# A change to a kernel

A Trainium2 kernel in raw Bass. Each change is traced through the code before it is run; then its result is given, and at the end why.

## The inputs

From the reference program:

~~~python
D_MODEL = 1024
BATCH = 1
SEQ = 1024
DEPTH = 2
HEAD_DIM = 64
N_HEADS = D_MODEL // HEAD_DIM
N_HEADS_A = N_HEADS // 2
N_HEADS_B = N_HEADS - N_HEADS_A
N_HEADS_C = N_HEADS
IDX_HEADS = 16
IDX_DIM = 64
TOPK_MAX = 256
DIL_PATTERNS = ((128, 1), (512, 4), (2048, 16))
Q_BLOCK = 128
D_FF = 2816
CONV_WIDTH = 3
P_DIM = 256
ROPE_THETA = 10000.0
EPS = 1e-6
N_EVEN = (DEPTH + 1) // 2
N_ODD = DEPTH // 2
EVEN_SPLITS = (N_HEADS_A * HEAD_DIM,) * 3 + (N_HEADS_A,) + (N_HEADS_B * HEAD_DIM,) * 3 + (IDX_HEADS * IDX_DIM, IDX_DIM, IDX_HEADS)
WIN_EVEN = int(sum(EVEN_SPLITS))
WIN_ODD = 3 * N_HEADS_C * HEAD_DIM
kernel_name = "fox_dsa_dilated_hybrid_trunk"
_drawn_inputs = setup_inputs
def setup_inputs(seed: int = 0) -> dict:
    key = jax.random.key(seed)
    ks = jax.random.split(key, 24)
    f32 = jnp.float32
    nrm = lambda k, shape, sc: jax.random.normal(k, shape, f32) * sc
    gain = lambda k, shape: 1.0 + 0.05 * jax.random.normal(k, shape, f32)
    return {
        "x": nrm(ks[0], (BATCH, SEQ, D_MODEL), 1.0),
        "p": nrm(ks[1], (DEPTH, BATCH, SEQ, P_DIM), 1.0),
        "norm_mix": gain(ks[2], (DEPTH, D_MODEL)),
        "w_in_even": nrm(ks[3], (N_EVEN, D_MODEL, WIN_EVEN), D_MODEL ** -0.5),
        "b_forget": 3.0 + 0.5 * jax.random.normal(ks[4], (N_EVEN, N_HEADS_A), f32),
        "q_norm_a": gain(ks[5], (N_EVEN, HEAD_DIM)),
        "k_norm_a": gain(ks[6], (N_EVEN, HEAD_DIM)),
        "q_norm_b": gain(ks[7], (N_EVEN, HEAD_DIM)),
        "k_norm_b": gain(ks[8], (N_EVEN, HEAD_DIM)),
        "w_in_odd": nrm(ks[9], (N_ODD, D_MODEL, WIN_ODD), D_MODEL ** -0.5),
        "q_norm_c": gain(ks[10], (N_ODD, HEAD_DIM)),
        "k_norm_c": gain(ks[11], (N_ODD, HEAD_DIM)),
        "w_out": nrm(ks[12], (DEPTH, D_MODEL, D_MODEL), 0.5 * D_MODEL ** -0.5),
        "norm_ffn": gain(ks[13], (DEPTH, D_MODEL)),
        "w_gate": nrm(ks[14], (DEPTH, D_MODEL, D_FF), D_MODEL ** -0.5),
        "w_up": nrm(ks[15], (DEPTH, D_MODEL, D_FF), D_MODEL ** -0.5),
        "conv_w": nrm(ks[16], (DEPTH, CONV_WIDTH, D_FF), CONV_WIDTH ** -0.5),
        "conv_b": nrm(ks[17], (DEPTH, D_FF), 0.02),
        "w_down": nrm(ks[18], (DEPTH, D_FF, D_MODEL), 0.5 * D_FF ** -0.5),
        "norm_ple": gain(ks[19], (DEPTH, D_MODEL)),
        "w_ple_gate": nrm(ks[20], (DEPTH, D_MODEL, D_MODEL), D_MODEL ** -0.5),
        "w_ple_proj": nrm(ks[21], (DEPTH, P_DIM, D_MODEL), 0.5 * P_DIM ** -0.5),
    }
def setup_inputs(seed=0):
    import zlib
    import numpy as np
    out = dict(_drawn_inputs(seed))
    spreads = {}
    factors = {'norm_mix': 4.154,
     'q_norm_a': 8.0,
     'k_norm_a': 8.0,
     'q_norm_b': 8.0,
     'k_norm_b': 8.0,
     'q_norm_c': 8.0,
     'k_norm_c': 8.0,
     'conv_b': 6.852,
     'norm_ple': 8.0}
    for name, (base, spread) in spreads.items():
        noise = np.random.default_rng([zlib.crc32(name.encode()), seed]).standard_normal(out[name].shape)
        drawn = base * np.exp(spread * noise) if base else spread * noise
        out[name] = __import__('jax').numpy.asarray(drawn.astype(out[name].dtype))
    for name, factor in factors.items():
        out[name] = (out[name] * factor).astype(out[name].dtype)
    return out
~~~

## The kernel

This version passes the check below. Parts that the changes do not touch are left out, as marked.

~~~python
from collections import namedtuple
from contextlib import ExitStack
import numpy as np
import concourse.bass as bass
from concourse import mybir
ALU = mybir.AluOpType
ACT = mybir.ActivationFunctionType
AX_X = mybir.AxisListType.X
F32 = mybir.dt.float32
F32R = mybir.dt.float32r
BF16 = mybir.dt.bfloat16
I32 = mybir.dt.int32
P = 128
D = 1024
SEQ = 1024
NT = SEQ // P
KD = D // P
HD = 64
FF = 2816
NFB = FF // P
# ... lines 21 to 27 left out
SCALE = HD ** -0.5
QA, KA, QB, KB_, QI = (512 * n for n in range(5))
# ... lines 30 to 35 stand in the diff
def host_tables():
    half = HD // 2
# ... lines 38 to 48 left out
    square = np.stack([np.eye(P), np.triu(np.ones((P, P))), np.ones((P, P)), fold]).astype(np.float32)
# ... lines 50 to 53 left out
def mm3(pe, out, a_hi, a_lo, b_hi, b_lo, start, stop):
    pe.matmul(out, a_hi, b_lo, start=start, stop=False)
    pe.matmul(out, a_lo, b_hi, start=False, stop=False)
# ... lines 57 to 62 stand in the diff
        self.ctx.__enter__()
# ... lines 64 to 70 stand in the diff
    def sem(self, name):
        self.used.append(self.nc.alloc_semaphore(f"{self.name}_{name}"))
        return self.used[-1]
    def block(self):
        return self.ctx.enter_context(self.nc.Block())
def recycle(nc):
# ... lines 77 to 142 stand in the diff
    kc = KD // CH
    TW = 96
    half = SEQ // 2
    HALF = HD // 2
    ident = square[:, 0, :]
    with Stage(nc, name) as st:
        raw = st.sb("raw", [P, 2, kc, 512])
        w_hi = st.sb("w_hi", [P, 2, KD, 512], F32R)
        w_lo = st.sb("w_lo", [P, 2, KD, 512], F32R)
# ... lines 152 to 154 left out
        feat = st.sb("feat", [P, SEQ])
        out = st.sb("out", [P, 2, 512])
# ... lines 157 to 163 stand in the diff
        stored = [st.sem(f"stored{b}") for b in range(2)]
        tail_hi, tail_lo, feat_done, feat_copied, tok_done, tok_copied = (
            st.sem(n) for n in ("tail_hi", "tail_lo", "feat_done", "feat_copied", "tok_done", "tok_copied"))
        hi_ready, lo_ready, filled, copied, turn_step, key_step = (
            st.sem(n) for n in ("hi_ready", "lo_ready", "filled", "copied", "turn_step", "key_step"))
        block = st.block()
        @block.sync
        def _(sp):
            def load(n):
                s, c = n // CH, n % CH
                if n >= 2:
                    sp.wait_ge(lo_ready, n - 1)
                sp.dma_start(raw[:, n % 2, :, :], strips[s][c * kc * P:(c + 1) * kc * P, :]
                             .rearrange("(k p) n -> p k n", p=P)).then_inc(raw_in[n % 2], 16)
# ... lines 178 to 211 left out
            def square(t):
                act.wait_ge(x_in[t], 16)
                feed.square(act, t)
# ... lines 215 to 247 left out
            def low(n):
                pool.wait_ge(hi_ready, n + 1)
                part = (slice(None), n // CH, slice(n % CH * kc, (n % CH + 1) * kc), slice(0, 512))
                pool.tensor_tensor(w_lo[part], raw[:, n % 2, :, :], w_hi[part].bitcast(F32), ALU.subtract).then_inc(lo_ready, 1)
# ... lines 252 to 265 left out
        def _(dve):
            halves = lambda z: z.rearrange("p (h i d) -> p h i d", i=2, d=HALF)
            def scale(t):
                dve.wait_ge(x_in[t], 16)
                feed.scale(dve, t)
# ... lines 271 to 291 left out
            for u in range(NT * S):
                s, t = u // NT, u % NT
                rotate(u)
                if s == 0 and t + 2 < NT:
                    if t + 3 < NT:
                        scale(t + 3)
                    feed.rest(dve, t + 2)
                if u == 6:
# ... lines 300 to 306 stand in the diff
            dve.tensor_tensor(part[:, :, 1, :], key[:, :, 0, :], angle[:, 1, :, :], ALU.mult).then_inc(key_step, 1)
            dve.wait_ge(key_step, 2)
            dve.tensor_tensor(key, key, angle[:, 0, :, :].unsqueeze(2).to_broadcast([P, NT, 2, HALF]), ALU.mult).then_inc(key_step, 1)
            dve.wait_ge(key_step, 3)
            dve.tensor_tensor(key[:, :, 0, :], key[:, :, 0, :], part[:, :, 0, :], ALU.add).then_inc(key_step, 1)
            dve.tensor_tensor(key[:, :, 1, :], key[:, :, 1, :], part[:, :, 1, :], ALU.subtract).then_inc(key_step, 1)
# ... lines 313 to 346 left out
def projection_stage(nc, name, x, gain, hi, lo, ident, strips, proj, vsplit, stats):
    S = len(strips)
    QK = S - 2
    CH = 4
    kc = KD // CH
    G = 512 // HD
    with Stage(nc, name) as st:
        raw = st.sb("raw", [P, 2, kc, 512])
        w_hi = st.sb("w_hi", [P, 2, KD, 512], F32R)
        w_lo = st.sb("w_lo", [P, 2, KD, 512], F32R)
        out = st.sb("out", [P, 2, 512])
        vout = st.sb("vout", [P, 2, G, 2, HD], F32R)
        sq = st.sb("sq", [P, 512])
# ... lines 360 to 366 stand in the diff
        hi_ready, lo_ready, filled, copied, rounded, rest_done, squared, summed, rstd_step = (
            st.sem(n) for n in ("hi_ready", "lo_ready", "filled", "copied", "rounded", "rest_done", "squared", "summed", "rstd_step"))
# ... lines 369 to 371 left out
        def _(sp):
            def load(n):
                s, c = n // CH, n % CH
                if n >= 2:
                    sp.wait_ge(lo_ready, n - 1)
                sp.dma_start(raw[:, n % 2, :, :], strips[s][c * kc * P:(c + 1) * kc * P, :]
                             .rearrange("(k p) n -> p k n", p=P)).then_inc(raw_in[n % 2], 16)
# ... lines 379 to 438 left out
            def low(n):
                s, c = n // CH, n % CH
                pool.wait_ge(hi_ready, n + 1)
                part = (slice(None), s % 2, slice(c * kc, (c + 1) * kc), slice(0, 512))
                pool.tensor_tensor(w_lo[part], raw[:, n % 2, :, :], w_hi[part].bitcast(F32), ALU.subtract).then_inc(lo_ready, 1)
# ... lines 444 to 491 left out
        def _(pe):
            feed.turn(pe, 0)
            feed.turn(pe, 1)
            for u in range(NT * S):
# ... lines 496 to 503 left out
                for k in range(KD):
                    if t == 0 and k % kc == 0:
                        pe.wait_ge(lo_ready, CH * s + k // kc + 1)
                    mm = mm3(pe, acc[:, u % 4, :], hi[:, k, t * P:(t + 1) * P], lo[:, k, t * P:(t + 1) * P],
                             w_hi[:, s % 2, k, :], w_lo[:, s % 2, k, :], k == 0, k == KD - 1)
# ... lines 509 to 528 stand in the diff
            def load(n):
                s, c = n // CH, n % CH
                if n >= 2:
                    sp.wait_ge(lo_ready, n - 1)
                sp.dma_start(raw[:, n % 2, :, :], w[c * kc * P:(c + 1) * kc * P, s * 512:(s + 1) * 512]
                             .rearrange("(k p) n -> p k n", p=P)).then_inc(raw_in[n % 2], 16)
            for n in range(S * CH):
                load(n)
                if n and x_src is not None:
# ... lines 538 to 549 stand in the diff
                split(n)
            for t in range(2, NT):
# ... lines 552 to 564 stand in the diff
            feed.rest(dve, 1)
            for u in range(NT * S):
                s, t = u // NT, u % NT
                if s == 0 and t + 2 < NT:
                    feed.rest(dve, t + 2)
                if s == 0 and x_src is not None:
                    dve.wait_ge(x_in[t], 16)
# ... lines 572 to 577 stand in the diff
            feed.turn(pe, 1)
            for u in range(NT * S):
                s, t = u // NT, u % NT
                if u >= 4:
                    pe.wait_ge(added, u - 3)
                if s == 0:
                    feed.ready(pe, t)
                for k in range(KD):
# ... lines 586 to 595 stand in the diff
    CH = KA_ // 2
    SLOTS = 6
# ... lines 598 to 600 left out
    with Stage(nc, name) as st:
        hi = st.sb("hi", [P, KD, SLOTS * P], F32R)
        lo = st.sb("lo", [P, KD, SLOTS * P], F32R)
# ... lines 604 to 606 left out
        raw = st.sb("raw", [P, 2, 2, 512])
        w_hi = st.sb("w_hi", [P, 2, KA_, 512], F32R)
        w_lo = st.sb("w_lo", [P, 2, KA_, 512], F32R)
        sg = st.sb("sg", [P, 2, 512])
# ... lines 611 to 618 stand in the diff
            st.sem(n) for n in ("hi_ready", "lo_ready", "filled", "sig_done", "prod_done", "added", "p_turned", "p_rounded", "p_rested"))
        block = st.block()
        U = len(UNITS)
        @block.sync
        def _(sp):
            def load(n):
                s, c = n // CH, n % CH
                if n >= 2:
                    sp.wait_ge(lo_ready, n - 1)
                w, at = (w_gate, 2 * c) if c < KD // 2 else (w_proj, 2 * c - KD)
                sp.dma_start(raw[:, n % 2, :, :], w[at * P:(at + 2) * P, s * 512:(s + 1) * 512]
                             .rearrange("(k p) n -> p k n", p=P)).then_inc(raw_in[n % 2], 16)
# ... lines 631 to 683 left out
            def low(n):
                s, c = n // CH, n % CH
                pool.wait_ge(hi_ready, n + 1)
                part = w_hi[:, s, 2 * c:2 * c + 2, :]
                pool.tensor_tensor(w_lo[:, s, 2 * c:2 * c + 2, :], raw[:, n % 2, :, :], part.bitcast(F32), ALU.subtract).then_inc(lo_ready, 1)
# ... lines 689 to 808 left out
def attention_stage(nc, name, proj, vsplit, q_at, k_at, v_at, nh, rope, q_gain, k_gain, rstd, q_grp, k_grp,
# ... lines 810 to 812 left out
    ROWS, ITEMS = order.rows, order.items
# ... lines 814 to 822 left out
    AHEAD = [(g, i) for it in ITEMS for ahead, g, i in order.logits.get(it, ()) if ahead]
# ... lines 824 to 826 left out
        raw = st.sb("raw", [P, 2, 2, NT, HD])
        xn = st.sb("xn", [P, 2, NT, HD])
# ... lines 829 to 834 left out
            col = st.sb("col", [P, 2, NT])
# ... lines 836 to 859 left out
        raw_in = [st.sem(f"raw_in{b}") for b in range(2)]
        turned, rounded, drained = (st.sem(n) for n in ("turned", "rounded", "drained"))
# ... lines 862 to 887 left out
            def load(h, b):
                for i, at in enumerate((q_at, k_at)):
                    sp.dma_start(raw[:, b, i, :, :],
                                 proj[:, bass.ds(h * HD + at, HD)].rearrange("(t p) c -> p t c", p=P)).then_inc(raw_in[b], 16)
# ... lines 892 to 1110 left out
            def turn(item, b, bank):
                kind, half = item
                for k in range(4):
                    t = half * 4 + k
                    if kind == "c":
                        src = col[:, b, t:t + 1].to_broadcast([P, P])
                    else:
                        src = stage[:, b, "qk".index(kind), t, :, :].rearrange("p c d -> p (c d)")
                    mm = pe.transpose(ring[:, bank, k * P:(k + 1) * P], src, ident)
                mm.then_inc(turned, 1)
# ... lines 1121 to 1217 left out
NSEL = NT - TSEL
class FirstStrip:
    def __init__(self, st, w, mask, consts, b_forget):
        self.w, self.kc, self.consts = w, KD // 4, consts
        self.raw = st.sb("raw", [P, 4, self.kc, 512])
        self.w_hi = st.sb("w_hi", [P, KD, 512], F32R)
        self.w_lo = st.sb("w_lo", [P, KD, 512], F32R)
        self.mask = mask
        self.bias = st.sb("bias", [P, 1, 8])
        self.bits = st.sb("bits", [P, 31], I32)
        self.seen = st.sb("seen", [P, NT - TSEL])
        self.b_forget = b_forget
        self.raw_in = [st.sem(f"raw_in{c}") for c in range(4)]
        self.hi_ready, self.lo_ready, self.const_in = st.sem("hi_ready"), st.sem("lo_ready"), st.sem("const_in")
    def load_consts(self, sp):
        for dst, src in ((self.mask[:], self.consts["mask"]), (self.bits[:], self.consts["bits"]), (self.seen[:], self.consts["seen"]),
                         (self.bias[:, 0, :], self.b_forget.partition_broadcast(P))):
            sp.dma_start(dst, src).then_inc(self.const_in, 16)
    def load(self, sp, c):
        rows = slice(c * self.kc * P, (c + 1) * self.kc * P)
        sp.dma_start(self.raw[:, c, :, :], self.w[rows, :].rearrange("(k p) n -> p k n", p=P)).then_inc(self.raw_in[c], 16)
# ... lines 1239 to 1246 left out
        raw = st.sb("raw", [P, 2, NSEL, HD])
# ... lines 1248 to 1253 left out
        raw_in = [st.sem(f"raw_in{b}") for b in range(2)]
        dup_in, turned, hi_done, lo_done, s_done, relu_done, acc_done, zeroed, s_free = (
            st.sem(n) for n in ("dup_in", "turned", "hi_done", "lo_done", "s_done", "relu_done", "acc_done", "zeroed", "s_free"))
# ... lines 1257 to 1260 left out
        def heads(engine, body, closing=None):
# ... lines 1262 to 1270 left out
            def load(h, b):
                sp.dma_start(raw[:, b, :, :], proj[T0 * P:SEQ, bass.ds(h * HD + QI, HD)].rearrange("(t p) c -> p t c", p=P)).then_inc(raw_in[b], 16)
# ... lines 1273 to 1338 left out
            def turn(h, b, n):
                lo_t, hi_t = halves[n]
                if n == 0:
                    pe.wait_ge(raw_in[b], (h - b) * 8 + 16)
                pe.wait_ge(lo_done, h * 2 + (1 + n))
                pe.sem_inc(seen, 1)
                for k in range(lo_t, hi_t):
                    mm = pe.transpose(ps_t[0:HD, n, (k - lo_t) * P:(k - lo_t + 1) * P], raw[:, b, k, :], ident)
                mm.then_inc(turned, 1)
# ... lines 1348 to 1369 left out
def project_select_stage(nc, name, hi, lo, strips, proj, vsplit, room, stats, score, mask, tail, square, decay, first):
    S = len(strips)
    QK = S - 2
    G = 512 // HD
    NB = 4
    CH = 4
    kc = KD // CH
    NH = 8
    junk, above, eq = (room[:, n * SEQ:(n + 1) * SEQ] for n in range(3))
    hits = room[:, 0:SELW // 2].bitcast(BF16)
    with Stage(nc, name) as st:
        raw = first.raw
        w_hi = [first.w_hi, st.sb("w_hi", [P, KD, 512], F32R)]
        w_lo = [first.w_lo, st.sb("w_lo", [P, KD, 512], F32R)]
# ... lines 1384 to 1386 left out
        half = st.sb("half", [P, NT, G])
        f, a, lf, before = (st.sb(n, [P, NT, NH]) for n in ("f", "a", "lf", "before"))
# ... lines 1389 to 1393 left out
        ps_d = st.ps("d", [P, NT, NH])
        raw_in, hi_ready, lo_ready, const_in = first.raw_in, first.hi_ready, first.lo_ready, first.const_in
        stored = [st.sem(f"stored{b}") for b in range(2)]
        vstored = [st.sem(f"vstored{b}") for b in range(2)]
        filled, copied, taken, rest_done, rstd_step, half_ready = (
            st.sem(n) for n in ("filled", "copied", "taken", "rest_done", "rstd_step", "half_ready"))
# ... lines 1400 to 1412 left out
            def load(s, c):
                sp.wait_ge(lo_ready, CH * (s - 1) + c + 1)
                sp.dma_start(raw[:, c, :, :], strips[s][c * kc * P:(c + 1) * kc * P, :]
                             .rearrange("(k p) n -> p k n", p=P)).then_inc(raw_in[c], 16)
# ... lines 1417 to 1476 left out
            def low(s, b, c):
                pool.wait_ge(hi_ready, s * CH + (c + 1))
                part = (slice(None), slice(c * kc, (c + 1) * kc), slice(0, 512))
                pool.tensor_tensor(w_lo[b][part], raw[:, c, :, :], w_hi[b][part].bitcast(F32), ALU.subtract).then_inc(lo_ready, 1)
# ... lines 1481 to 1563 left out
        def _(pe):
            def body(s, b):
                if isinstance(s, int) and s == QK:
# ... lines 1567 to 1569 left out
                    pe.matmul(flat(ps_d), square[:, 2, :], flat(before), start=False, stop=True).then_inc(sums_done, 1)
                for t in range(NT):
                    pe.wait_ge(taken, NT * s + (t + 1))
                    for k in range(KD):
                        if t == 0 and k % kc == 0:
                            pe.wait_ge(lo_ready, s * CH + (k // kc + 1))
                        mm = mm3(pe, acc[:, t % NB, :], hi[:, k, t * P:(t + 1) * P], lo[:, k, t * P:(t + 1) * P],
                                 w_hi[b][:, k, :], w_lo[b][:, k, :], k == 0, k == KD - 1)
# ... lines 1578 to 1600 stand in the diff
        (gu_done, g_in, base_done, conv1, conv_done, gelu_done, prod_done, hi_done, lo_done, unit_free, down_done,
         added) = (st.sem(n) for n in ("gu_done", "g_in", "base_done", "conv1", "conv_done", "gelu_done", "prod_done",
                                       "hi_done", "lo_done", "unit_free", "down_done", "added"))
        block = st.block()
        @block.sync
        def _(sp):
            def load_gu(blk, b):
                for n, w in enumerate((w_gate, w_up)):
                    sp.dma_start(raw[n][:, b, :].rearrange("p (k n) -> p k n", n=P),
# ... lines 1610 to 1621 stand in the diff
                for b in range(2):
                    sp.wait_ge(w_lo_done, i * 6 + (2 * b + 2))
                    load_gu(2 * i + (b + 2), b)
                sp.wait_ge(w_lo_done, i * 6 + 6)
# ... lines 1626 to 1628 left out
        def _(act):
            def split_gu(grp, b):
                for n in range(2):
                    act.wait_ge(raw_in[n][b], grp * 16 + 16)
                    act.activation(w_hi[n][:, b, :], raw[n][:, b, :], ACT.Copy).then_inc(w_hi_done, 1)
# ... lines 1634 to 1656 left out
            def body(grp, last):
# ... lines 1658 to 1660 left out
                    if not last:
                        next_gu(grp, b)
# ... lines 1663 to 1684 stand in the diff
            next_gu(0, 0)
            for half in range(2):
# ... lines 1687 to 1694 left out
        def _(pool):
            def low(k):
# ... lines 1697 to 1710 stand in the diff
            def low(grp, k):
                n, b = (k % 2, k // 2) if k < 4 else (2, k - 4)
                dve.wait_ge(w_hi_done, grp * 6 + (k + 1))
                if isinstance(grp, int) and (grp, k) == (1, 0):
                    dve.wait_ge(w_lo_done, 6)
                dve.tensor_tensor(w_lo[n][:, b, :], raw[n][:, b, :], w_hi[n][:, b, :].bitcast(F32), ALU.subtract).then_inc(w_lo_done, 1)
# ... lines 1717 to 1740 left out
            def body(grp, last):
# ... lines 1742 to 1749 left out
                if not last:
                    for k in range(2, 6):
# ... lines 1752 to 1775 stand in the diff
            with dve.Fori(0, NG - 2) as i:
                body(i + 1, False)
            body(NG - 1, True)
        @block.tensor
        def _(pe):
            def body(grp):
                feeding = isinstance(grp, int)
                for b in range(2):
                    for half in range(2):
                        u = 4 * grp + (2 * b + half)
                        cols = slice(half * 512, half * 512 + 512)
# ... lines 1787 to 1794 stand in the diff
                                mm = mm3(pe, ps_gu[:, half, n, :], w_hi[n][:, b, k * P:(k + 1) * P], w_lo[n][:, b, k * P:(k + 1) * P],
# ... lines 1796 to 1804 stand in the diff
                        pe.wait_ge(lo_done, grp * 4 + 3)
                    if t == NT // 2:
                        pe.wait_ge(lo_done, grp * 4 + 4)
                    for n in range(2):
                        m = 2 * t + n
                        pe.wait_ge(added, grp * 16 + (m + 1))
                        for b in range(2):
                            mm = mm3(pe, ps_d[:, m % 4, :], a_hi[:, b, t * P:(t + 1) * P], a_lo[:, b, t * P:(t + 1) * P],
                                     w_hi[2][:, b, n * 512:(n + 1) * 512], w_lo[2][:, b, n * 512:(n + 1) * 512], b == 0, b == 1)
                        mm.then_inc(down_done, 1)
# ... lines 1815 to 1825 stand in the diff
def load_stage(nc, name, pairs):
    with Stage(nc, name) as st:
        moved = st.sem("moved")
        block = st.block()
        @block.sync
        def _(sp):
            for dst, src in pairs:
                sp.dma_start(dst, src).then_inc(moved, 16)
            sp.wait_ge(moved, 16 * len(pairs))
def trunk(nc, a, out):
# ... lines 1836 to 1838 left out
    Stage.used.clear()
    with Stage(nc, "k") as top:
        x = top.sb("x", [P, NT, D])
# ... lines 1842 to 1857 stand in the diff
                        lo = hs.sb("lo", [P, KD, SEQ], F32R)
                        w = a["w_in_even"][0]
                        index_projection_stage(nc, L + "qi", x, a["x"][0], square, a["c_square"].rearrange("s p c -> p s c"),
# ... lines 1861 to 1863 left out
                        with Stage(nc, L + "w") as ws:
                            first = FirstStrip(ws, w[:, HEADS_SRC[0]:HEADS_SRC[0] + 512], mask,
# ... lines 1866 to 1872 left out
                        hi = hs.sb("hi", [P, KD, SEQ], F32R)
                        lo = hs.sb("lo", [P, KD, SEQ], F32R)
# ... lines 1875 to 1878 left out
                with Stage(nc, L + "m") as ms:
                    merged = ms.sb("merged", [P, NT, D])
# ... lines 1881 to 1887 left out
                    else:
                        with Stage(nc, L + "att") as at:
                            sliding = at.sb("mask", [P, SEQ])
                            masks = [sliding[:, SEQ - (t + 1) * P:SEQ] for t in range(NT)]
                            attention_stage(nc, L + "dil", proj, vsplit, 0, 1024, 0, 16, a["c_rope"], a["q_norm_c"][0], a["k_norm_c"][0],
# ... lines 1893 to 1906 stand in the diff
            recycle(nc)
# ... lines 1908 to 1922 left out
~~~

## The check

Each version is built for the chip and then run in the instruction-level simulator with its race detector on. The run must end, and the outputs must be finite and agree with the reference within bounds. A version can fail by a data race, a semaphore race, a deadlock, NaN or inf, wrong values, a read of memory that it has not written, or a refusal by the build. The simulator fills memory that was never written with NaN and refuses most reads of bytes that still belong to an earlier tile. The race detector takes semaphore waits and drains, with what follows from them, as order. Queue order serves between TensorE's matmuls and transposes, except in the row-tile case below; on another engine it does not order a compute instruction's write after an earlier compute instruction's read, whatever the distance. It also counts as data races, when nothing orders them, two engines on one PSUM bank and 32-partition quadrant, reads included; two matmuls from different row tiles of one tiling mode into one bank and quadrant; and two Pool instructions in which different Q7 cores both read or both write the same 16 partitions, the cores being counted from each operand's start partition. A wait on an engine's compute instruction covers its earlier compute instructions. Most reads of SBUF or PSUM bytes last written under another tensor's name are refused, padding included.

## Change 1, to the kernel above

~~~diff
--- before.py
+++ after.py
@@ -30,6 +30,9 @@
 PROJW = 3072
 F_AT, KI_AT, WI_AT = 0, 8, 72
 TAILW = 88
+KB = 1024
+MERGED_AT, HI_AT, LO_AT, STRIP_AT = (32 * n * KB for n in range(4))
+EXTRA_AT, SMALL_AT = 160 * KB, 172 * KB
 INDEX_SRC = [3080, 3592]
 HEADS_SRC = [0, 512, 1544, 2056, 1024, 2568]
 ODD_VALUES = (4, 5)
@@ -57,6 +60,7 @@
     return pe.matmul(out, a_hi, b_hi, start=False, stop=stop)
 class Stage:
     used = []
+    zone = 0
     def __init__(self, nc, name):
         self.nc, self.name, self.ctx = nc, name, ExitStack()
     def __enter__(self):
@@ -64,7 +68,9 @@
         return self
     def __exit__(self, *a):
         return self.ctx.__exit__(*a)
-    def sb(self, name, shape, dt=F32):
+    def sb(self, name, shape, dt=F32, at=None):
+        if at is not None:
+            return self.nc.alloc_sbuf_tensor_at(f"{self.name}_{name}", shape, dt, offset=self.zone + at)
         return self.ctx.enter_context(self.nc.sbuf_tensor(f"{self.name}_{name}", shape, dt))
     def ps(self, name, shape, dt=F32):
         return self.ctx.enter_context(self.nc.psum_tensor(f"{self.name}_{name}", shape, dt))
@@ -77,66 +83,71 @@
     nc.clear_and_free_semaphores(list(Stage.used))
     Stage.used.clear()
     nc.all_engine_barrier()
+class Norm:
+    def __init__(self, st, xn, junk, gain, at=None):
+        self.xn, self.junk, self.g = xn, junk, gain
+        self.ss, self.half, self.rstd = (st.sb(n, [P, NT], at=None if at is None else at + 32 * i)
+                                         for i, n in enumerate(("ss", "mhalf", "rstd")))
 class Feed:
-    def __init__(self, st, src, hi, lo, banks, ident, gain=None, xn=None, junk=None, slots=NT):
-        self.src, self.hi, self.lo, self.banks, self.ident, self.gain, self.slots = src, hi, lo, banks, ident, gain, slots
-        if gain is not None:
-            self.xn = st.sb("xn", [P, 2, D]) if xn is None else xn
-            self.junk = st.sb("junk", [P, D])[:] if junk is None else junk
-            self.g = st.sb("gain", [P, D])
-            self.ss, self.half, self.rstd = (st.sb(n, [P, NT]) for n in ("ss", "mhalf", "rstd"))
+    def __init__(self, st, src, hi, lo, banks, ident, gain=None, norm=None, slot=lambda t: t, first=0, tag="f_"):
+        self.src, self.hi, self.lo, self.banks, self.ident, self.gain, self.slot = src, hi, lo, banks, ident, gain, slot
+        self.norm, self.first = norm, first
         self.gain_in, self.squared, self.mean, self.rooted, self.scaled = (
-            st.sem(n) for n in ("gain_in", "f_squared", "f_mean", "f_rooted", "f_scaled"))
-        self.turned, self.rounded, self.rested = (st.sem(n) for n in ("f_turned", "f_rounded", "f_rested"))
+            st.sem(tag + n) for n in ("gain_in", "squared", "mean", "rooted", "scaled"))
+        self.turned, self.rounded, self.rested = (st.sem(tag + n) for n in ("turned", "rounded", "rested"))
     def load(self, sp):
-        sp.dma_start(self.g[:], self.gain.partition_broadcast(P)).then_inc(self.gain_in, 16)
+        sp.dma_start(self.norm.g[:], self.gain.partition_broadcast(P)).then_inc(self.gain_in, 16)
     def square(self, act, t):
-        if t:
-            act.wait_ge(self.squared, t)
-        act.activation(self.junk, self.src[:, t, :], ACT.Square, accum_out=self.ss[:, t:t + 1]).then_inc(self.squared, 1)
+        n = t - self.first
+        if n:
+            act.wait_ge(self.squared, n)
+        act.activation(self.norm.junk, self.src[:, t, :], ACT.Square, accum_out=self.norm.ss[:, t:t + 1]).then_inc(self.squared, 1)
     def prepare(self, pool):
-        pool.memset(self.half[:], -0.5).then_inc(self.mean, 1)
+        pool.memset(self.norm.half[:], -0.5).then_inc(self.mean, 1)
         pool.wait_ge(self.mean, 1)
     def root(self, pool, t):
-        part = self.ss[:, t:t + 1]
-        pool.wait_ge(self.squared, t + 1)
+        n = t - self.first
+        part = self.norm.ss[:, t:t + 1]
+        pool.wait_ge(self.squared, n + 1)
         pool.tensor_scalar(part, part, 1.0 / D, EPS, ALU.mult, ALU.add).then_inc(self.mean, 1)
-        pool.wait_ge(self.mean, t + 2)
-        pool.tensor_tensor(self.rstd[:, t:t + 1], part, self.half[:, t:t + 1], ALU.pow).then_inc(self.rooted, 1)
+        pool.wait_ge(self.mean, n + 2)
+        pool.tensor_tensor(self.norm.rstd[:, t:t + 1], part, self.norm.half[:, t:t + 1], ALU.pow).then_inc(self.rooted, 1)
     def scale(self, dve, t):
+        n = t - self.first
         if t == 0:
             dve.wait_ge(self.gain_in, 16)
-        if t >= 2:
-            dve.wait_ge(self.turned, 2 * (t - 1))
-        dve.wait_ge(self.rooted, t + 1)
-        dve.scalar_tensor_tensor(self.xn[:, t % 2, :], self.src[:, t, :], self.rstd[:, t:t + 1], self.g[:],
+        if n >= 2:
+            dve.wait_ge(self.turned, 2 * (n - 1))
+        dve.wait_ge(self.rooted, n + 1)
+        dve.scalar_tensor_tensor(self.norm.xn[:, t % 2, :], self.src[:, t, :], self.norm.rstd[:, t:t + 1], self.norm.g[:],
                                  ALU.mult, ALU.mult).then_inc(self.scaled, 1)
     def turn(self, pe, t):
+        n = t - self.first
         if self.gain is not None:
-            pe.wait_ge(self.scaled, t + 1)
+            pe.wait_ge(self.scaled, n + 1)
         for h in range(2):
-            if t >= 2:
-                pe.wait_ge(self.rested, 2 * (t - 2) + h + 1)
+            if n >= 2:
+                pe.wait_ge(self.rested, 2 * (n - 2) + h + 1)
             for k in range(4):
                 col = (4 * h + k) * P
-                src = self.src[:, t, col:col + P] if self.gain is None else self.xn[:, t % 2, col:col + P]
+                src = self.src[:, t, col:col + P] if self.gain is None else self.norm.xn[:, t % 2, col:col + P]
                 mm = pe.transpose(self.banks[t % 2][h][:, k * P:(k + 1) * P], src, self.ident)
             mm.then_inc(self.turned, 1)
     def part(self, t, h):
-        at = t % self.slots * P
+        at = self.slot(t) * P
         return slice(None), slice(4 * h, 4 * h + 4), slice(at, at + P)
     def round(self, act, t):
         for h in range(2):
-            act.wait_ge(self.turned, 2 * t + h + 1)
+            act.wait_ge(self.turned, 2 * (t - self.first) + h + 1)
             act.activation(self.hi[self.part(t, h)], self.banks[t % 2][h].rearrange("p (k n) -> p k n", n=P),
                            ACT.Copy).then_inc(self.rounded, 1)
     def rest(self, dve, t):
         for h in range(2):
-            dve.wait_ge(self.rounded, 2 * t + h + 1)
+            dve.wait_ge(self.rounded, 2 * (t - self.first) + h + 1)
             dve.tensor_tensor(self.lo[self.part(t, h)], self.banks[t % 2][h].rearrange("p (k n) -> p k n", n=P),
                               self.hi[self.part(t, h)].bitcast(F32), ALU.subtract).then_inc(self.rested, 1)
     def ready(self, pe, t):
-        pe.wait_ge(self.rested, 2 * (t + 1))
+        pe.wait_ge(self.rested, 2 * (t - self.first + 1))
 def index_projection_stage(nc, name, x, x_src, square, square_src, gain, hi, lo, strips, tails, proj, at, tail, rope):
     S = len(strips)
     CH = 4
@@ -157,7 +168,8 @@
         angle = st.sb("angle", [P, 2, NT, HALF])
         acc = st.ps("acc", [P, 4, 512])
         tp = st.ps("tp", [P, 4, 512])
-        feed = Feed(st, x, hi, lo, [[tp[:, 2 * i + h, :] for h in range(2)] for i in range(2)], ident, gain, junk=feat[:])
+        norm = Norm(st, st.sb("xn", [P, 2, D]), feat[:], st.sb("gain", [P, D]))
+        feed = Feed(st, x, hi, lo, [[tp[:, 2 * i + h, :] for h in range(2)] for i in range(2)], ident, gain, norm)
         square_in, tail_in, angle_in = st.sem("square_in"), st.sem("tail_in"), st.sem("angle_in")
         x_in = [st.sem(f"x_in{t}") for t in range(NT)]
         raw_in = [st.sem(f"raw_in{b}") for b in range(2)]
@@ -300,7 +312,7 @@
                     dve.wait_ge(tail_hi, 1)
                     dve.tensor_tensor(wt_lo[:, :, 0:TAILW], raw_t[:, :, 0:TAILW], wt_hi[:, :, 0:TAILW].bitcast(F32), ALU.subtract).then_inc(tail_lo, 1)
             key = tail[:, :, KI_AT:KI_AT + HD].rearrange("p t (i d) -> p t i d", i=2)
-            part = feed.xn[:, 0, 0:NT * HD].rearrange("p (t i d) -> p t i d", i=2, d=HALF)
+            part = norm.xn[:, 0, 0:NT * HD].rearrange("p (t i d) -> p t i d", i=2, d=HALF)
             dve.wait_ge(feed.turned, 2 * NT)
             dve.wait_ge(tok_copied, 2)
             dve.tensor_tensor(part[:, :, 0, :], key[:, :, 1, :], angle[:, 1, :, :], ALU.mult).then_inc(key_step, 1)
@@ -360,7 +372,8 @@
         half = st.sb("half", [P, NT, G])
         acc = st.ps("acc", [P, 4, 512])
         tp = st.ps("tp", [P, 4, 512])
-        feed = Feed(st, x, hi, lo, [[tp[:, 2 * i + h, :] for h in range(2)] for i in range(2)], ident, gain)
+        norm = Norm(st, st.sb("xn", [P, 2, D]), st.sb("junk", [P, D])[:], st.sb("gain", [P, D]))
+        feed = Feed(st, x, hi, lo, [[tp[:, 2 * i + h, :] for h in range(2)] for i in range(2)], ident, gain, norm)
         raw_in = [st.sem(f"raw_in{b}") for b in range(2)]
         stored = [st.sem(f"stored{b}") for b in range(2)]
         vstored = [st.sem(f"vstored{b}") for b in range(2)]
@@ -509,20 +522,35 @@
                 mm.then_inc(filled, 1)
                 if s == 0 and t + 2 < NT:
                     feed.turn(pe, t + 2)
-def output_stage(nc, name, merged, hi, lo, ident, w, x, x_src=None):
+class FfnBuffers:
+    def __init__(self, st, gain, w_gate, w_up):
+        self.gain, self.sources = gain, (w_gate, w_up)
+        self.raw = [st.sb(f"raw_{n}", [P, 2, 1024], at=MERGED_AT + 8 * i * KB) for i, n in enumerate("gud")]
+        places = [STRIP_AT + n * KB for n in (0, 8, 32)]
+        self.w_hi = [st.sb(f"w_hi_{n}", [P, 2, 1024], F32R, at=at) for n, at in zip("gud", places)]
+        places = [STRIP_AT + n * KB for n in (16, 24, 40)]
+        self.w_lo = [st.sb(f"w_lo_{n}", [P, 2, 1024], F32R, at=at) for n, at in zip("gud", places)]
+        self.act_f = st.sb("act_f", [P, 2, 512], at=MERGED_AT + 28 * KB)
+        self.norm = Norm(st, self.raw[2], self.act_f[:].rearrange("p a b -> p (a b)"), st.sb("gain", [P, D], at=MERGED_AT + 24 * KB), SMALL_AT)
+def output_stage(nc, name, merged, hi, lo, ident, w, x, nxt, x_src=None):
     S = 2
     CH = 4
     kc = KD // CH
+    AHEAD = NT - 1
     with Stage(nc, name) as st:
-        raw = st.sb("raw", [P, 2, kc, 512])
-        w_hi = st.sb("w_hi", [P, S, KD, 512], F32R)
-        w_lo = st.sb("w_lo", [P, S, KD, 512], F32R)
+        raw = st.sb("raw", [P, 2, kc, 512], at=EXTRA_AT)
+        w_hi = [st.sb(f"w_hi{s}", [P, KD, 512], F32R, at=STRIP_AT + 32 * s * KB) for s in range(S)]
+        w_lo = [st.sb(f"w_lo{s}", [P, KD, 512], F32R, at=STRIP_AT + (32 * s + 16) * KB) for s in range(S)]
         acc = st.ps("acc", [P, 4, 512])
         tp = st.ps("tp", [P, 4, 512])
-        feed = Feed(st, merged, hi, lo, [[tp[:, 2 * i + h, :] for h in range(2)] for i in range(2)], ident)
+        banks = [[tp[:, 2 * i + h, :] for h in range(2)] for i in range(2)]
+        feed = Feed(st, merged, hi, lo, banks, ident)
+        nfeed = Feed(st, x, hi, lo, banks, ident, nxt.gain, nxt.norm, tag="n_")
         raw_in = [st.sem(f"raw_in{b}") for b in range(2)]
         x_in = [st.sem(f"x_in{t}") for t in range(NT)]
-        hi_ready, lo_ready, filled, added = (st.sem(n) for n in ("hi_ready", "lo_ready", "filled", "added"))
+        n_raw_in = [st.sem(f"n_raw_in{b}") for b in range(2)]
+        hi_ready, lo_ready, filled, added, n_hi_ready, n_lo_ready = (
+            st.sem(n) for n in ("hi_ready", "lo_ready", "filled", "added", "n_hi_ready", "n_lo_ready"))
         block = st.block()
         @block.sync
         def _(sp):
@@ -538,12 +566,22 @@
                     sp.dma_start(x[:, n - 1, :], x_src[(n - 1) * P:n * P, :]).then_inc(x_in[n - 1], 16)
             if x_src is not None:
                 sp.dma_start(x[:, NT - 1, :], x_src[(NT - 1) * P:NT * P, :]).then_inc(x_in[NT - 1], 16)
+            sp.wait_ge(feed.turned, 2 * NT)
+            nfeed.load(sp)
+            for b in range(2):
+                for dst, src in zip(nxt.raw, nxt.sources):
+                    sp.dma_start(dst[:, b, :].rearrange("p (k n) -> p k n", n=P),
+                                 src[:, b * P:(b + 1) * P].rearrange("(k p) n -> p k n", p=P)).then_inc(n_raw_in[b], 16)
         @block.scalar
         def _(act):
             def split(n):
                 s, c = n // CH, n % CH
                 act.wait_ge(raw_in[n % 2], 16 * (n // 2 + 1))
-                act.activation(w_hi[:, s, c * kc:(c + 1) * kc, :], raw[:, n % 2, :, :], ACT.Copy).then_inc(hi_ready, 1)
+                act.activation(w_hi[s][:, c * kc:(c + 1) * kc, :], raw[:, n % 2, :, :], ACT.Copy).then_inc(hi_ready, 1)
+            def split_next(b):
+                act.wait_ge(n_raw_in[b], 32)
+                for n in range(2):
+                    act.activation(nxt.w_hi[n][:, b, :], nxt.raw[n][:, b, :], ACT.Copy).then_inc(n_hi_ready, 1)
             feed.round(act, 0)
             feed.round(act, 1)
             for n in range(CH):
@@ -552,13 +590,30 @@
                 feed.round(act, t)
                 if t >= 4:
                     split(CH + t - 4)
+            act.wait_ge(filled, NT)
+            split_next(0)
+            split_next(1)
+            for t in range(AHEAD):
+                act.wait_ge(added, NT + t + 1)
+                nfeed.square(act, t)
+                if t:
+                    nfeed.round(act, t - 1)
+            nfeed.round(act, AHEAD - 1)
         @block.gpsimd
         def _(pool):
             for n in range(S * CH):
                 s, c = n // CH, n % CH
                 pool.wait_ge(hi_ready, n + 1)
-                part = (slice(None), s, slice(c * kc, (c + 1) * kc), slice(0, 512))
-                pool.tensor_tensor(w_lo[part], raw[:, n % 2, :, :], w_hi[part].bitcast(F32), ALU.subtract).then_inc(lo_ready, 1)
+                part = (slice(None), slice(c * kc, (c + 1) * kc), slice(0, 512))
+                pool.tensor_tensor(w_lo[s][part], raw[:, n % 2, :, :], w_hi[s][part].bitcast(F32), ALU.subtract).then_inc(lo_ready, 1)
+            nfeed.prepare(pool)
+            for k in range(4):
+                n, b = k % 2, k // 2
+                pool.wait_ge(n_hi_ready, k + 1)
+                pool.tensor_tensor(nxt.w_lo[n][:, b, :], nxt.raw[n][:, b, :], nxt.w_hi[n][:, b, :].bitcast(F32),
+                                   ALU.subtract).then_inc(n_lo_ready, 1)
+            for t in range(AHEAD):
+                nfeed.root(pool, t)
         @block.vector
         def _(dve):
             feed.rest(dve, 0)
@@ -572,6 +627,10 @@
                 cols = x[:, t, s * 512:(s + 1) * 512]
                 dve.wait_ge(filled, u + 1)
                 dve.tensor_tensor(cols, acc[:, u % 4, :], cols, ALU.add).then_inc(added, 1)
+                if s == 1 and t:
+                    nfeed.rest(dve, t - 1)
+                if s == 1 and t < AHEAD:
+                    nfeed.scale(dve, t)
         @block.tensor
         def _(pe):
             feed.turn(pe, 0)
@@ -586,10 +645,12 @@
                     if t == 0 and k % kc == 0:
                         pe.wait_ge(lo_ready, CH * s + k // kc + 1)
                     mm = mm3(pe, acc[:, u % 4, :], hi[:, k, t * P:(t + 1) * P], lo[:, k, t * P:(t + 1) * P],
-                             w_hi[:, s, k, :], w_lo[:, s, k, :], k == 0, k == KD - 1)
+                             w_hi[s][:, k, :], w_lo[s][:, k, :], k == 0, k == KD - 1)
                 mm.then_inc(filled, 1)
                 if s == 0 and t + 2 < NT:
                     feed.turn(pe, t + 2)
+                if s == 1 and t:
+                    nfeed.turn(pe, t - 1)
 def ple_stage(nc, name, x, gain, ident, p_in, w_gate, w_proj):
     KP = PD // P
     KA_ = KD + KP
@@ -611,8 +672,9 @@
         ps_g = st.ps("ps_g", [P, 2, 512])
         ps_p = st.ps("ps_p", [P, 2, 512])
         tp = st.ps("tp", [P, 4, 512])
-        feed = Feed(st, x, hi, lo, [[tp[:, 2 * i + h, :] for h in range(2)] for i in range(2)], ident, gain,
-                    junk=sg[:].rearrange("p a b -> p (a b)"), slots=SLOTS)
+        norm = Norm(st, st.sb("xn", [P, 2, D]), sg[:].rearrange("p a b -> p (a b)"), st.sb("gain", [P, D]))
+        feed = Feed(st, x, hi, lo, [[tp[:, 2 * i + h, :] for h in range(2)] for i in range(2)], ident, gain, norm,
+                    slot=lambda t: t % SLOTS)
         raw_in = [st.sem(f"raw_in{b}") for b in range(2)]
         p_in_sem = [st.sem(f"p_in{i}") for i in range(2)]
         hi_ready, lo_ready, filled, sig_done, prod_done, added, p_turned, p_rounded, p_rested = (
@@ -1578,23 +1640,20 @@
                     mm.then_inc(filled, 1)
             pe.sem_inc(taken, NB)
             strip_loop(pe, body)
-def ffn_stage(nc, name, x, gain, hi, lo, w_gate, w_up, w_down, conv_w, conv_b, ident):
+def ffn_stage(nc, name, x, buf, hi, lo, w_gate, w_up, w_down, conv_w, conv_b, ident):
     NG = NFB // 2
+    LAST = NT - 1
+    raw, w_hi, w_lo, act_f = buf.raw, buf.w_hi, buf.w_lo, buf.act_f
     with Stage(nc, name) as st:
-        cw4 = st.sb("cw4", [4 * NFB, P])
-        cw = st.sb("cw", [P, 4, 32])
-        raw = [st.sb(f"raw_{n}", [P, 2, 1024]) for n in "gud"]
-        w_hi = [st.sb(f"w_hi_{n}", [P, 2, 1024], F32R) for n in "gud"]
-        w_lo = [st.sb(f"w_lo_{n}", [P, 2, 1024], F32R) for n in "gud"]
-        g = st.sb("g", [P, SEQ + P])
-        c = st.sb("c", [P, 2, 512])
-        act_f = st.sb("act_f", [P, 2, 512])
-        a_hi = st.sb("a_hi", [P, 2, SEQ], F32R)
-        a_lo = st.sb("a_lo", [P, 2, SEQ], F32R)
+        g = st.sb("g", [P, SEQ + P], at=EXTRA_AT)
+        c = st.sb("c", [P, 2, 512], at=EXTRA_AT + 4608)
+        cw = st.sb("cw", [P, 4, 32], at=EXTRA_AT + 8704)
+        cw4 = st.sb("cw4", [4 * NFB, P], at=EXTRA_AT + 9216)
+        a_hi = st.sb("a_hi", [P, 2, SEQ], F32R, at=STRIP_AT + 48 * KB)
+        a_lo = st.sb("a_lo", [P, 2, SEQ], F32R, at=STRIP_AT + 56 * KB)
         ps_gu = st.ps("gu", [P, 2, 2, 512])
         ps_d = st.ps("d", [P, 4, 512])
-        feed = Feed(st, x, hi, lo, [[ps_d[:, 2 * i + h, :] for h in range(2)] for i in range(2)], ident, gain,
-                    xn=raw[2], junk=g[:, P:P + D])
+        feed = Feed(st, x, hi, lo, [[ps_d[:, 2 * i + h, :] for h in range(2)] for i in range(2)], ident, buf.gain, buf.norm, first=LAST)
         cw_in, cw_t, ready = st.sem("cw_in"), st.sem("cw_t"), st.sem("ready")
         raw_in = [[st.sem(f"raw_in_{n}{b}") for b in range(2)] for n in "gud"]
         w_hi_done, w_lo_done = st.sem("w_hi_done"), st.sem("w_lo_done")
@@ -1610,12 +1669,12 @@
                                  w[:, bass.ds(blk * P, P)].rearrange("(k p) n -> p k n", p=P)).then_inc(raw_in[n][b], 16)
             def load_down(blk, b):
                 sp.dma_start(raw[2][:, b, :], w_down[bass.ds(blk * P, P), :]).then_inc(raw_in[2][b], 16)
-            feed.load(sp)
-            load_gu(0, 0)
+            for n in range(2):
+                for b in range(2):
+                    sp.sem_inc(raw_in[n][b], 16)
             sp.dma_start(cw4[0:3 * NFB, :], conv_w.rearrange("c (b p) -> (c b) p", p=P)).then_inc(cw_in, 16)
             sp.dma_start(cw4[3 * NFB:4 * NFB, :], conv_b.rearrange("(b p) -> b p", p=P)).then_inc(cw_in, 16)
-            load_gu(1, 1)
-            sp.wait_ge(feed.turned, 2 * NT)
+            sp.wait_ge(feed.turned, 2)
             for b in range(2):
                 load_down(b, b)
             with sp.Fori(0, NG - 1) as i:
@@ -1663,22 +1722,11 @@
                 if not last:
                     act.wait_ge(down_done, grp * 16 + 17)
                     split_down(grp + 1)
-            for t in range(3):
-                feed.square(act, t)
-            feed.round(act, 0)
-            split_gu(0, 0)
-            feed.square(act, 3)
-            for t in range(1, 4):
-                feed.round(act, t)
-            for t in range(4, NT):
-                feed.square(act, t)
-            split_gu(0, 1)
-            feed.round(act, 4)
-            feed.round(act, 5)
-            feed.round(act, 6)
-            feed.round(act, 7)
+            act.sem_inc(w_hi_done, 4)
+            feed.square(act, LAST)
+            feed.round(act, LAST)
             act.wait_ge(ready, 2)
-            act.wait_ge(feed.squared, NT)
+            act.wait_ge(feed.squared, 1)
             unit(0, 0, 0)
             unit(0, 0, 1)
             split_down(0)
@@ -1697,14 +1745,10 @@
                 n, b = (k % 2, k // 2) if k < 4 else (2, k - 4)
                 pool.wait_ge(w_hi_done, k + 1)
                 pool.tensor_tensor(w_lo[n][:, b, :], raw[n][:, b, :], w_hi[n][:, b, :].bitcast(F32), ALU.subtract).then_inc(w_lo_done, 1)
+            pool.sem_inc(w_lo_done, 4)
             feed.prepare(pool)
-            for t in range(3):
-                feed.root(pool, t)
-            low(0)
-            low(1)
-            for t in range(3, NT):
-                feed.root(pool, t)
-            for k in range(2, 6):
+            feed.root(pool, LAST)
+            for k in range(4, 6):
                 low(k)
         @block.vector
         def _(dve):
@@ -1752,24 +1796,10 @@
                         low(grp + 1, k)
             dve.sem_inc(conv_done, 1)
             dve.memset(g[:, 0:2], 0.0).then_inc(ready, 1)
-            feed.scale(dve, 0)
-            feed.scale(dve, 1)
-            feed.rest(dve, 0)
-            feed.scale(dve, 2)
-            feed.rest(dve, 1)
-            feed.scale(dve, 3)
-            feed.rest(dve, 2)
-            feed.scale(dve, 4)
-            feed.rest(dve, 3)
+            feed.scale(dve, LAST)
             dve.wait_ge(cw_t, 1)
             dve.tensor_copy(cw[:, :, 0:NFB], ps_gu[:, 1, 1, 0:4 * NFB].rearrange("p (a b) -> p a b", b=NFB)).then_inc(ready, 1)
-            feed.scale(dve, 5)
-            feed.rest(dve, 4)
-            feed.scale(dve, 6)
-            feed.rest(dve, 5)
-            feed.scale(dve, 7)
-            feed.rest(dve, 6)
-            feed.rest(dve, 7)
+            feed.rest(dve, LAST)
             dve.wait_ge(ready, 2)
             dve.wait_ge(w_lo_done, 4)
             body(0, False)
@@ -1787,8 +1817,8 @@
                         if half == 0:
                             pe.wait_ge(w_lo_done, grp * 6 + (2 * b + 2))
                         pe.wait_ge(unit_free, u + 1)
-                        if feeding and b == 0:
-                            feed.ready(pe, 4 * half + 3)
+                        if feeding and b == 0 and half == 1:
+                            feed.ready(pe, LAST)
                             pe.wait_ge(ready, 2)
                         for n in range(2):
                             for k in range(KD):
@@ -1796,9 +1826,10 @@
                                          hi[:, k, cols], lo[:, k, cols], k == 0, k == KD - 1)
                             if n == 1:
                                 mm.then_inc(gu_done, 1)
-                            if feeding and b == 0 and half == 0:
-                                feed.turn(pe, 4 + 2 * n)
-                                feed.turn(pe, 5 + 2 * n)
+                            if feeding and b == 0 and half == 0 and n == 0:
+                                pe.wait_ge(cw_in, 32)
+                                pe.transpose(ps_gu[:, 1, 1, 0:4 * NFB], cw4[:], ident[0:4 * NFB, 0:4 * NFB]).then_inc(cw_t, 1)
+                                feed.turn(pe, LAST)
                 pe.wait_ge(w_lo_done, grp * 6 + 6)
                 for t in range(NT):
                     if t == 0:
@@ -1815,11 +1846,6 @@
             pe.sem_inc(unit_free, 2)
             pe.sem_inc(added, 4)
             pe.sem_inc(down_done, 1)
-            for t in range(3):
-                feed.turn(pe, t)
-            pe.wait_ge(cw_in, 32)
-            pe.transpose(ps_gu[:, 1, 1, 0:4 * NFB], cw4[:], ident[0:4 * NFB, 0:4 * NFB]).then_inc(cw_t, 1)
-            feed.turn(pe, 3)
             body(0)
             with pe.Fori(0, NG - 1) as i:
                 body(i + 1)
@@ -1842,16 +1868,17 @@
         square = top.sb("square", [P, 4, P])
         ident = square[:, 0, :]
         fold = square[:, 3, 0:HD]
+        stats = top.sb("stats", [P, NT, 32])
+        Stage.zone = nc.sbuf_base
         for layer in range(2):
             L = f"l{layer}"
             even = layer == 0
             with Stage(nc, L + "mix") as mix:
-                stats = mix.sb("stats", [P, NT, 32])
                 if even:
                     flat = x[:].rearrange("p t d -> p (t d)")
                     score, room = flat[:, 0:SELW], flat[:, SELW:]
-                    mask = mix.sb("mask", [P, 2 * P])
-                    decay = mix.sb("decay", [P, NT, 8])
+                    mask = mix.sb("mask", [P, 2 * P], at=SMALL_AT - 512)
+                    decay = mix.sb("decay", [P, NT, 8], at=SMALL_AT + 512)
                     with Stage(nc, L + "h") as hs:
                         tail = hs.sb("tail", [P, NT, TAILW])
                         hi = hs.sb("hi", [P, KD, SEQ], F32R)
@@ -1893,14 +1920,13 @@
                                             stats, 0, 16, masks, None, merged, 0, ident, fold, None,
                                             mask_load=(sliding[:], a["c_mask"][1]))
                     recycle(nc)
-                    hi = ms.sb("hi", [P, KD, SEQ], F32R)
-                    lo = ms.sb("lo", [P, KD, SEQ], F32R)
-                    output_stage(nc, L + "out", merged, hi, lo, ident, a["w_out"][layer], x, a["x"][0] if even else None)
-            recycle(nc)
-            with Stage(nc, L + "ffn") as hs:
-                hi = hs.sb("hi", [P, KD, SEQ], F32R)
-                lo = hs.sb("lo", [P, KD, SEQ], F32R)
-                ffn_stage(nc, L + "ff", x, a["norm_ffn"][layer], hi, lo, a["w_gate"][layer], a["w_up"][layer], a["w_down"][layer],
+            hi = top.sb(L + "hi", [P, KD, SEQ], F32R, at=HI_AT)
+            lo = top.sb(L + "lo", [P, KD, SEQ], F32R, at=LO_AT)
+            with Stage(nc, L + "ff") as fs:
+                buf = FfnBuffers(fs, a["norm_ffn"][layer], a["w_gate"][layer], a["w_up"][layer])
+                output_stage(nc, L + "out", merged, hi, lo, ident, a["w_out"][layer], x, buf, a["x"][0] if even else None)
+                recycle(nc)
+                ffn_stage(nc, L + "ff", x, buf, hi, lo, a["w_gate"][layer], a["w_up"][layer], a["w_down"][layer],
                           a["conv_w"][layer], a["conv_b"][layer], ident)
             recycle(nc)
             ple_stage(nc, L + "pg", x, a["norm_ple"][layer], ident, a["p"][layer, 0], a["w_ple_gate"][layer], a["w_ple_proj"][layer])
~~~

### Trace

1. Hunks in order.
 - Constants: fixed offsets. MERGED 0, HI 32K, LO 64K, STRIP 96K, EXTRA 160K, SMALL 172K.
 - `Stage.sb` gains `at`, an absolute placement above `zone`.
 - `Norm` is split out of `Feed`, and `Feed` gains `first`, `slot` and `tag`.
 - `index_projection_stage`, `projection_stage` and `ple_stage` pass a `Norm`.
 - `FfnBuffers` lays FFN tiles over `merged` and the strip area.
 - `output_stage` adds `nfeed` for tiles 0..6, and loads and splits the first gate/up blocks.
 - `ffn_stage` feeds only tile 7 and preloads semaphores.
 - `trunk` moves `stats` to `top`, `mask`/`decay` to fixed places, and `hi`/`lo` to fixed places.

2. Space, in bytes. `top` holds x 32768, square 2048 and stats 1024, so the zone starts at 35840 if nothing lies below. The highest tensor is `decay`, at SMALL_AT+512 = 176640, 256 bytes long, ending at 176896. The sum is 212736, and about 212,800 can be used. That leaves under 100 bytes. It fits, but a larger hidden base would break it.

3. Overlaps among fixed tiles.
 - Output: `raw` 160–168K, w_hi0 96–112K, w_lo0 112–128K, w_hi1 128–144K, w_lo1 144–160K.
 - FFN: w_hi g/u 96–112K, w_lo g/u 112–128K, w_hi_d 128–136K, w_lo_d 136–144K, a_hi 144–152K, a_lo 152–160K.
 - EXTRA: g 4608, c to 8704, cw to 9216, cw4 to 9728, under 12288.
 - MERGED: raw g/u/d 0–24K, gain 24–28K, act_f 28–32K.
 Live tiles are disjoint within each stage.

4. Do stack stages reach `mask` at 171.5K? In index projection: tail 2816, hi/lo 65536, raw 8192, w 65536, feat and out 8192, xn 8192, gain 4096, norm 96, angle 2048, and three tail weights at 96 columns 9216. The total is 173920, against 175616. The selection and attention stages are partly left out and cannot be summed; printed pieces stay below.

5. Is `merged` at zone+0? `mix` now puts nothing on the stack, so `ms.sb("merged", ...)` is the first stack tile after `top`, provided `nc.sbuf_base` is the current base. Its context closes before `output_stage` reads it, but no later stack tile is allocated before the reads: both stages use `at` for SBUF. Its bytes and name stand until overwritten.

6. When are those bytes overwritten? `sp.wait_ge(feed.turned, 2 * NT)` needs 16, meaning all eight tiles have been transposed. Then gain and raw are loaded. ACT writes `act_f` after `filled` ≥ 8, later than turn(7), which PE issues after u=5. DVE writes raw_d as xn after `gain_in` 16, itself behind the turned wait. All are ordered.

7. Strip 0 reuse. ACT's `split_next` follows `act.wait_ge(filled, NT)`, so matmuls u=0..7 are complete; they waited on `lo_ready`, which covers Pool's reads of w_hi0. Pool writes nxt.w_lo after `n_hi_ready` k+1, later still. The order of k, (n=0,b=0), (1,0), (0,1), (1,1), matches ACT's. `n_raw_in[b]` takes 16+16 and is waited at 32, the full count.

8. `nfeed` by hand.
 - t=0 (u=8): DVE adds, so added=9. ACT square(0) waits for 9. Pool root(0) waits squared 1, then mean 2. DVE scale(0) waits rooted 1.
 - u=9: PE matmuls, then turn(0) waits scaled 1. DVE adds (added 10). ACT square(1), round(0) waits turned 1. DVE rest(0), scale(1).
 - t=4: turn(3) needs rested 3 and 4, from rest(1) at u=10.
 - t=7: turn(6) waits scaled 7 from u=14; ACT's closing round(6) and DVE's rest(6) at u=15 finish it.
 No cycle appears.

9. Does DVE's scale read x behind its own add unsafely? `rooted` depends on ACT, which waited `added`, so the write is complete.

10. PSUM `tp` banks are shared by the two feeds. turn(0) has no rested wait of its own, but scaled 1 follows DVE's rest(6) and rest(7) of the first feed, issued by u=5, and a wait on an engine's compute instruction covers its earlier compute instructions. ACT's rounds precede those rests. turn(1) has scaled 2. `acc` banks keep their `added` wait.

11. `hi`/`lo` overwriting. round(t-1) waits `turned`, raised by PE after u=8+t, while the last reader of slot t-1 is u=8+t-1. Slot 7 is not written here. `rest` follows `rounded`. Closed.

12. FFN start: the block ends and `recycle` has an all-engine barrier. ACT adds 4 to `w_hi_done`, Pool 4 to `w_lo_done`, SP 16 to each gate/up `raw_in`. Pool low(4), low(5) wait 5 and 6, reached only by split_down. SP's w_lo_done waits at i=0 are 2, 4, 6: the first two pass at once, and raw g/u have no remaining readers.

13. `raw_in` for group 1 waits 32, from 16 by SP and a DMA's 16. SP issues that DMA after its own increments, so 32 has one meaning. The Trainium skill's DMA page, however, says a DMA semaphore must be 0 at first DMA use. This departs from it: a possible refusal, though the stated check names no such test and the arithmetic is sound.

14. Tile 7, with n=0. square(7) raises squared 1; root waits mean 2; scale skips the gain wait because t is not 0, and gain was landed and waited for in the preceding stage under the same tensor. xn slot 1 is raw_d[1]; SP holds load_down for turned 2. rest gives 2; `feed.ready(pe, LAST)` waits 2 before half 1. Half 0 reads tiles 0..3, written earlier.

15. PE order in body(0): w_lo_done 2, unit_free 1, gate matmuls, cw4 transpose into the half 1, n=1 bank after cw_in 32, then turn(7) on ps_d banks 2 and 3. DVE's scale precedes its cw_t wait, so no loop forms. DVE's copy raises `ready` 2, and PE waits for that before half 1. ps_d use in the down phase follows rested 2.

16. Removed waits: the g junk hazard disappears because junk is act_f, and `act.wait_ge(feed.squared, 1)` still precedes the units. g's unit writes are left out, and whether conv touches never-written columns beyond SEQ+2 cannot be seen.

17. Names: `l0ff` is shared by FfnBuffers and ffn_stage, but the tensor names differ; `n_` separates semaphores. Layer 1 repeats with the same zone.

18. Weighing: no ordered-access fault was found. The riskiest new access is nfeed's reuse of `tp` and of `hi` slots, closed by `pe.wait_ge(self.scaled, n + 1)` and the `turned` wait. The remaining risks are the narrow margin and the preloaded DMA semaphore. The forecast is that the version passes.

Verdict before the run: it passes the check (chance of passing: 77 in 100).

### Result

The version passed the check. It also gave the right result on a Trainium2 chip.

## Why change 1 passed

A near version failed with a data race:

~~~text
RaceCondition: Single-core race (core 0)
WRITE(l0ff_mhalf) without proper synchronization with prior op WRITE(l0ff_raw_g_8605) that updates l0out_n_raw_in0 to 16, but this WRITE only waited on l0out_n_raw_in0 >= 0 since its last clear or decrement (26 increments before that are not counted). The prior op is SDMA packets on HWDGE queue of SP (qSPDynamicHW) engines 0,1,2,3,4,5,6,7,8,9,10,11,12,13,14,15 (#203 on engine 0).
[cut]
~~~

From that version to this one:

~~~diff
--- before.py
+++ after.py
@@ -85,7 +85,8 @@
     nc.all_engine_barrier()
 class Norm:
-    def __init__(self, st, xn, junk, gain):
+    def __init__(self, st, xn, junk, gain, at=None):
         self.xn, self.junk, self.g = xn, junk, gain
-        self.ss, self.half, self.rstd = (st.sb(n, [P, NT]) for n in ("ss", "mhalf", "rstd"))
+        self.ss, self.half, self.rstd = (st.sb(n, [P, NT], at=None if at is None else at + 32 * i)
+                                         for i, n in enumerate(("ss", "mhalf", "rstd")))
 class Feed:
     def __init__(self, st, src, hi, lo, banks, ident, gain=None, norm=None, slot=lambda t: t, first=0, tag="f_"):
@@ -531,5 +532,5 @@
         self.w_lo = [st.sb(f"w_lo_{n}", [P, 2, 1024], F32R, at=at) for n, at in zip("gud", places)]
         self.act_f = st.sb("act_f", [P, 2, 512], at=MERGED_AT + 28 * KB)
-        self.norm = Norm(st, self.raw[2], self.act_f[:].rearrange("p a b -> p (a b)"), st.sb("gain", [P, D], at=MERGED_AT + 24 * KB))
+        self.norm = Norm(st, self.raw[2], self.act_f[:].rearrange("p a b -> p (a b)"), st.sb("gain", [P, D], at=MERGED_AT + 24 * KB), SMALL_AT)
 def output_stage(nc, name, merged, hi, lo, ident, w, x, nxt, x_src=None):
     S = 2
~~~

The weak point is where `Norm`'s three [P, NT] tiles lie, 32 bytes each. `FfnBuffers` places its large tiles by offset, with `raw_g` at `MERGED_AT`, which is zone + 0. A tile made without `at` comes from the stack. With the `mix` stages closed, that stack likely restarts at the same base, although the allocator is not printed.

The near version made `ss`, `mhalf` and `rstd` that way. Its message names the pair: a write of `l0ff_mhalf` against the SP DMA's write of `l0ff_raw_g_8605`, with no wait on `l0out_n_raw_in0`. The memset is likely `nfeed.prepare(pool)`, which follows Pool's loop over `hi_ready`, whose waits reach only the `w_out` loads, and waits for neither `n_raw_in` semaphore. The two names share bytes, so a wait alone would leave one overwriting the other.

The passing line ends in `SMALL_AT)`, and `Norm` adds `at + 32 * i`. The tiles take 176128 to 176224 above the zone, past every `FfnBuffers` tile. `mask` at `SMALL_AT - 512` spans 175616 to 176640 and covers those bytes, but it belongs to the earlier mix phase, and `recycle(nc)`, with its all-engine barrier, stands before `output_stage`.

The deciding rule comes from the message: a DMA's write and an engine's write to the same bytes need a wait or other synchronization between them.

The trace in hindsight. The trace came closest in step 5: "both stages use `at` for SBUF". That holds only because `FfnBuffers` passes `SMALL_AT` to `Norm`, an argument that no step mentions. Step 3 lists the fixed tiles without `ss`, `mhalf` and `rstd`, and no step sees that they reuse `mask`'s bytes. Step 18 names the `tp` and `hi` reuse as riskiest, so the near version's fault was not examined.

Recounting gives 35840 + 176896 = 212736, as step 2 says. Steps 2, 4 and 16 rest on unprinted lines or an assumed base. The pass settles that the layout fits and that step 13's preloaded semaphores are accepted. The chip run gave the right result with them, although the skill's DMA page asks for 0 at first DMA use.

To carry over. When tiles move to fixed offsets over a freed stack region, list every tile made in that stage, the small ones inside helper classes included, and check that each has its own offset. For each byte range reused, find the barrier or the wait that puts its last old access before its first new one.
